# A change to a kernel

A Trainium2 kernel in raw Bass. Each change is traced through the code before it is run; then its result is given, and at the end why.

## The inputs

From the reference program:

~~~python
D_MODEL = 1024
BATCH = 1
SEQ = 256
DEPTH = 1
HEAD_DIM = 64
DIFF_WIDTH = D_MODEL // 2
DIFF_V_DIM = 2 * HEAD_DIM
N_DIFF_HEADS = DIFF_WIDTH // DIFF_V_DIM
MOBA_WIDTH = D_MODEL - DIFF_WIDTH
N_MOBA_HEADS = MOBA_WIDTH // HEAD_DIM
MIX_WIDTH = DIFF_WIDTH + MOBA_WIDTH
DQ_COLS = N_DIFF_HEADS * 2 * HEAD_DIM
DK_COLS = N_DIFF_HEADS * 2 * HEAD_DIM
DV_COLS = N_DIFF_HEADS * DIFF_V_DIM
MQ_COLS = N_MOBA_HEADS * HEAD_DIM
MK_COLS = N_MOBA_HEADS * HEAD_DIM
MV_COLS = N_MOBA_HEADS * HEAD_DIM
IN_WIDTH = DQ_COLS + DK_COLS + DV_COLS + MQ_COLS + MK_COLS + MV_COLS
Q_BLOCK = 128
MOBA_Q_BLOCK = 64
MOBA_BLOCK = 256
MOBA_TOPK = 3
N_BUCKETS = 32
MAX_DISTANCE = 128
N_BIAS_HEADS = N_DIFF_HEADS + N_MOBA_HEADS
N_GROUPS = 4
EXPERTS_PER_GROUP = 8
N_EXPERTS = N_GROUPS * EXPERTS_PER_GROUP
EXPERT_TOPK = 2
EXPERT_FF = D_MODEL // 2
EPS = 1e-6
NEG = -1e30
kernel_name = "hymba_diff_moba_hmoe_block"
_drawn_inputs = setup_inputs
def setup_inputs(seed: int = 0) -> dict:
    key = jax.random.key(seed)
    ks = jax.random.split(key, 24)
    f32 = jnp.float32
    nrm = lambda k, shape, s: jax.random.normal(k, shape, f32) * s
    gain = lambda k, shape: 1.0 + 0.05 * jax.random.normal(k, shape, f32)
    d = D_MODEL
    return {
        "x": nrm(ks[0], (BATCH, SEQ, d), 1.0),
        "c": nrm(ks[1], (BATCH, d), 1.0),
        "w_ada": nrm(ks[2], (DEPTH, d, 6 * d), 0.5 * d ** -0.5),
        "b_ada": nrm(ks[3], (DEPTH, 6 * d), 0.01),
        "pre_mix_gain": gain(ks[4], (DEPTH, d)),
        "post_mix_gain": gain(ks[5], (DEPTH, d)),
        "pre_ffn_gain": gain(ks[6], (DEPTH, d)),
        "post_ffn_gain": gain(ks[7], (DEPTH, d)),
        "w_in": nrm(ks[8], (DEPTH, d, IN_WIDTH), d ** -0.5),
        "lambda_q1": nrm(ks[9], (DEPTH, HEAD_DIM), 0.1),
        "lambda_k1": nrm(ks[10], (DEPTH, HEAD_DIM), 0.1),
        "lambda_q2": nrm(ks[11], (DEPTH, HEAD_DIM), 0.1),
        "lambda_k2": nrm(ks[12], (DEPTH, HEAD_DIM), 0.1),
        "diff_head_gain": gain(ks[13], (DEPTH, DIFF_V_DIM)),
        "w_out": nrm(ks[14], (DEPTH, MIX_WIDTH, d), MIX_WIDTH ** -0.5),
        "rel_bias": nrm(ks[15], (N_BUCKETS, N_BIAS_HEADS), 0.5),
        "w_group": nrm(ks[16], (DEPTH, d, N_GROUPS), d ** -0.5),
        "b_group": nrm(ks[17], (DEPTH, N_GROUPS), 0.01),
        "w_expert": nrm(ks[18], (DEPTH, d, N_EXPERTS), d ** -0.5),
        "b_expert": nrm(ks[19], (DEPTH, N_EXPERTS), 0.01),
        "w_gate": nrm(ks[20], (DEPTH, N_EXPERTS, d, EXPERT_FF), d ** -0.5),
        "w_up": nrm(ks[21], (DEPTH, N_EXPERTS, d, EXPERT_FF), d ** -0.5),
        "w_down": nrm(ks[22], (DEPTH, N_EXPERTS, EXPERT_FF, d), EXPERT_FF ** -0.5),
    }
def setup_inputs(seed=0):
    import zlib
    import numpy as np
    out = dict(_drawn_inputs(seed))
    spreads = {}
    factors = {'post_ffn_gain': 4.15,
     'lambda_q1': 8.0,
     'lambda_k1': 2.767,
     'b_group': 3.262,
     'b_expert': 2.959}
    for name, (base, spread) in spreads.items():
        noise = np.random.default_rng([zlib.crc32(name.encode()), seed]).standard_normal(out[name].shape)
        drawn = base * np.exp(spread * noise) if base else spread * noise
        out[name] = jnp.asarray(drawn.astype(out[name].dtype))
    for name, factor in factors.items():
        out[name] = (out[name] * factor).astype(out[name].dtype)
    return out
~~~

## The kernel

This version passes the check below. Parts that the changes do not touch are left out, as marked.

~~~python
import math
from contextlib import ExitStack
import concourse.bass as bass
from concourse import mybir
P = 128
SEQ, D = 256, 1024
TT = SEQ // P
DC = D // P
HEAD = 64
N_DIFF, N_MOBA = 4, 8
N_BIAS = N_DIFF + N_MOBA
PAIRS = N_DIFF + N_MOBA // 2
N_BUCKETS, MAX_DISTANCE = 32, 128
N_GROUPS, PER_GROUP = 4, 8
N_EXPERTS = N_GROUPS * PER_GROUP
FF = D // 2
FC = FF // P
EPS, NEG = 1e-6, -1e30
LAMBDA_INIT = 0.8 - 0.6 * math.exp(-0.3 * 0)
UW = 2048
RING = 12
UPE = 6
SPLITS = 4
SLOTS = 64
PASSES = SEQ // SLOTS
def prologue_units():
    units = [("ada", 0, k) for k in range(DC)]
    ada2 = [("ada", a, k) for a in (1, 2) for k in range(DC)]
    for b in range(6):
        units += [("win", b, 0), ("win", b, 1)]
        n = 3 if b < 4 else 2
        units += ada2[:n]
        ada2 = ada2[n:]
    return units + [("wout", u, 0) for u in range(4)]
UNITS = prologue_units()
BASE = len(UNITS)
UNIT_AT = {u: n for n, u in enumerate(UNITS)}
ADA_ORDER = [u for u in UNITS if u[0] == "ada"]
def slot_of(n):
    return n % RING
def uses_of(n):
    return n // RING + 1
def buckets():
    exact = N_BUCKETS // 2
    def bucket(d):
        if d < exact:
            return d
        return min(exact + int(math.log(d / exact) / math.log(MAX_DISTANCE / exact) * (N_BUCKETS - exact)),
                   N_BUCKETS - 1)
# ... lines 50 to 53 left out
        else:
            out.append([d, d, bucket(d)])
    return out
def build(nc, x, c, w_ada, b_ada, pre_mix_gain, post_mix_gain, pre_ffn_gain, post_ffn_gain, w_in,
          lambda_q1, lambda_k1, lambda_q2, lambda_k2, diff_head_gain, w_out, rel_bias,
          w_group, b_group, w_expert, b_expert, w_gate, w_up, w_down, out):
    f32, f32r, i32 = mybir.dt.float32, mybir.dt.float32r, mybir.dt.int32
    ALU, ACT, AX = mybir.AluOpType, mybir.ActivationFunctionType, mybir.AxisListType
    ctx = ExitStack()
    with ctx:
        def sb(name, shape, dt=f32, at=ctx):
            return at.enter_context(nc.sbuf_tensor(name, shape, dt))
        def sem(name):
            return ctx.enter_context(nc.semaphore(name))
        W, WL = [], []
        for slot in range(RING):
            with nc.sbuf_tensor(f"W{slot}", [P, UW], f32) as w:
                W.append(w)
            WL.append(sb(f"WL{slot}", [P, UW], f32r))
        X = sb("X", [P, TT, D])
        Hn = sb("Hn", [P, TT, D])
        G2 = sb("G2", [P, D])
        ident = sb("ident", [P, P])
        ones = sb("ones", [P, P])
        stack2 = sb("stack2", [P, SLOTS])
        before = sb("before", [P, P])
        slot_no = sb("slot_no", [P, 2 * SLOTS])
        num32 = sb("num32", [P, TT, N_EXPERTS])
        cT = sb("cT", [P, DC])
        cS = sb("cS", [P, DC])
        st = sb("st", [P, 64])
# ... lines 85 to 88 left out
        LE = N_EXPERTS + 1
        PG = sb("PG", [P, LE, 2, TT])
        posm = PG[:, :, 0, :].rearrange("p e t -> p t e")
        gates = PG[:, :, 1, :].rearrange("p e t -> p t e")
        cur = sb("cur", [P, 2, 2, TT])
        maxcnt = sb("maxcnt", [1, 1], i32)
        rt = sb("rt", [P, 10, TT, N_EXPERTS])
        logits = sb("logits", [P, TT, N_GROUPS + N_EXPERTS])
        early = ExitStack()
        MOD = sb("MOD", [P, 5 * D], at=early)
        MODG = sb("MODG", [P, D], at=early)
        gain = sb("gain", [P, 3, D], at=early)
        hT = sb("hT", [P, DC, SEQ], at=early)
        qkT = sb("qkT", [P, 16, SEQ], at=early)
        toe = sb("toe", [P, N_BIAS, SEQ], at=early)
        S = sb("S", [P, 2, 2, 3 * P], at=early)
        PT = sb("PT", [P, 2, 3 * P], at=early)
        tabT = sb("tabT", [N_BIAS, N_BUCKETS], at=early)
        line = sb("line", [N_BIAS, 3 * P], at=early)
        flip = sb("flip", [P, P], at=early)
        lams = sb("lams", [P, 4, HEAD], at=early)
        early.close()
        sq = MOD[:, 0:D]
        rs = MOD[:, D:2 * D]
        WH = sb("WH", [P, SPLITS, UW], f32r)
        HH = sb("HH", [P, TT, D], f32r)
        HL = sb("HL", [P, TT, D], f32r)
        XT = sb("XT", [P, DC, 2, SLOTS], f32r)
        GU = sb("GU", [P, 2 * FF])
        SG = sb("SG", [P, FC * SLOTS])
        HID = sb("HID", [P, FC, SLOTS])
        HT = sb("HT", [P, FC, 2, SLOTS], f32r)
        YH = sb("YH", [P, D], f32r)
        YL = sb("YL", [P, D], f32r)
        OH = sb("OH", [P, 2, TT, 2 * SLOTS])
        OR = sb("OR", [P, 2, TT, SLOTS], f32r)
        OG = sb("OG", [P, 2, TT, 2 * SLOTS])
        ST = sb("ST", [P, 2, SEQ], f32r)
        gcol = sb("gcol", [P, 2])
        junk = W[0][:, 0:D]
        PS = ctx.enter_context(nc.psum_tensor("PS", [P, 8, 512], f32))
        ACC = PS[:, 4:8, :].rearrange("p (t n) f -> p t (n f)", t=TT)
        line_dram = nc.dram_tensor("line_dram", [N_BIAS, 3 * P], f32).ap()
# ... lines 132 to 134 left out
        router_in, hgain_in, line_out, toe_in = (sem(n) for n in ("router_in", "hgain_in", "line_out", "toe_in"))
        mod_zero, consts, table_set, pool_step = (sem(n) for n in ("mod_zero", "consts", "table_set", "pool_step"))
        c_silu, toe_mm, toe_ready, mod_mm, mod_row = (sem(n) for n in ("c_silu", "toe_mm", "toe_ready", "mod_mm", "mod_row"))
        stat_sq, stat_std, stat_inv = sem("stat_sq"), sem("stat_std"), sem("stat_inv")
        h_ready, hT_mm, hT_ready = sem("h_ready"), sem("hT_mm"), sem("hT_ready")
# ... lines 140 to 143 left out
        out_mm, x2_ready, logit_mm, dve_step = (sem(n) for n in ("out_mm", "x2_ready", "logit_mm", "dve_step"))
        group_sub, group_exp, pair_sub, pair_exp = (sem(n) for n in ("group_sub", "group_exp", "pair_sub", "pair_exp"))
        routed, pos_mm, placed = (sem(n) for n in ("routed", "pos_mm", "placed"))
        hi_ready, lo_ready, split_used = sem("hi_ready"), sem("lo_ready"), sem("split_used")
        onehot_ready, prep_mm, gather_mm, scatT_ready, xt_ready = (
            sem(n) for n in ("onehot_ready", "prep_mm", "gather_mm", "scatT_ready", "xt_ready"))
        gu_read, gt_mm, silu_ready, hid_step, hid_ready, hh_ready, hl_ready = (
            sem(n) for n in ("gu_read", "gt_mm", "silu_ready", "hid_step", "hid_ready", "hh_ready", "hl_ready"))
        zero_ready, acc_zero = sem("zero_ready"), sem("acc_zero")
        yh_ready, yl_ready, scat_mm = sem("yh_ready"), sem("yl_ready"), sem("scat_mm")
        cur_ready, pass_shift, final_row, stored = sem("cur_ready"), sem("pass_shift"), sem("final_row"), sem("stored")
        block = ctx.enter_context(nc.Block())
        def by_pairs(eng, pair):
            pair(0)
            with eng.Fori(1, N_EXPERTS // 2) as i:
                pair(i)
        def all_passes(eng, one_pass):
            one_pass(0)
            most = eng.value_load(maxcnt[0:1, 0:1], min_val=0, max_val=SEQ)
            for p in range(1, PASSES):
                with eng.If(most > SLOTS * p):
                    one_pass(p)
        def experts_before(i, odd, p):
            return i * 2 + (odd + N_EXPERTS * p)
        def units_before(i, odd, p, u):
            return i * (2 * UPE) + (UPE * odd + u + N_EXPERTS * UPE * p)
        def turn_in_pass(i, odd):
            return odd if isinstance(i, int) else 2
        def ring_slot(odd, u):
            return slot_of(BASE + UPE * odd + u)
        def unit_source(e, u):
            if u < 4:
                w = (w_gate, w_up)[u // 2]
                v = w.rearrange("l e (h k p) f -> h (l e) p k f", p=P, h=2)[u % 2]
            else:
                v = w_down.rearrange("l e (h k p) f -> h (l e) p k f", p=P, h=2)[u - 4]
            return v[bass.ds(e, 1)].rearrange("a p k f -> p (a k) f")
        @block.sync
        def _(sp):
            def load(n, source):
                k = source.shape[1]
                sp.dma_start(W[slot_of(n)][:].rearrange("p (k f) -> p k f", k=k), source).then_inc(unit_in[slot_of(n)], 16)
            def wait_reader(n):
                kind, a, b = UNITS[n]
                if kind == "ada":
                    sp.wait_ge(ada_used, ADA_ORDER.index(UNITS[n]) + 1)
                elif kind == "win":
                    sp.wait_ge(win_used, a + 1)
                else:
                    sp.wait_ge(out_mm, TT)
# ... lines 194 to 221 left out
            for t in range(TT):
                sp.wait_ge(final_row, t + 1)
                sp.dma_start(out_v[:, t, :], Hn[:, t, :]).then_inc(stored, 16)
            sp.wait_ge(stored, 16 * TT)
        @block.gpsimd
        def _(pool):
            nc.gpsimd.memset(MOD[:], 0.0).then_inc(mod_zero, 1)
            nc.gpsimd.memset(MODG[:], 0.0).then_inc(mod_zero, 1)
            nc.gpsimd.memset(ones[:], 1.0).then_inc(pool_step, 1)
            nc.gpsimd.memset(epsb[:], EPS).then_inc(consts, 1)
            pool.wait_ge(pool_step, 1)
            nc.gpsimd.affine_select(out=ident[:], in_=ones[:], compare_op=ALU.is_equal, fill=0.0, base=0,
                                    pattern=[[-1, P]], channel_multiplier=1).then_inc(consts, 1)
            nc.gpsimd.affine_select(out=flip[:], in_=ones[:], compare_op=ALU.is_equal, fill=0.0, base=1 - P,
                                    pattern=[[1, P]], channel_multiplier=1).then_inc(consts, 1)
            nc.gpsimd.affine_select(out=before[:], in_=ones[:], compare_op=ALU.is_gt, fill=0.0, base=0,
                                    pattern=[[1, P]], channel_multiplier=-1).then_inc(consts, 1)
            nc.gpsimd.iota(slot_no[:], pattern=[[0, 2], [1, SLOTS]], base=0, channel_multiplier=0,
                           allow_small_or_imprecise_dtypes=True).then_inc(consts, 1)
            nc.gpsimd.iota(num32[:], pattern=[[0, TT], [1, N_EXPERTS]], base=-64, channel_multiplier=0,
                           allow_small_or_imprecise_dtypes=True).then_inc(consts, 1)
            pool.wait_ge(consts, 2)
            nc.gpsimd.tensor_tensor(stack2[:], ident[:, 0:SLOTS], ident[:, SLOTS:P], ALU.add).then_inc(consts, 1)
            nc.gpsimd.memset(line[:], NEG).then_inc(pool_step, 1)
            pool.wait_ge(pool_step, 2)
            pool.wait_ge(tab_in, 16)
            spread = buckets()
            for lo, hi, b in spread:
                nc.gpsimd.tensor_scalar(line[:, 255 - hi:256 - lo], ones[0:N_BIAS, 0:1].to_broadcast([N_BIAS, hi - lo + 1]),
                                        tabT[:, b:b + 1], None, ALU.mult).then_inc(table_set, 1)
            pool.wait_ge(table_set, len(spread))
            pool.dma_start(line_dram, line[:]).then_inc(line_out, 16)
            pool.wait_ge(line_out, 16)
            pool.dma_start(toe[:], bass.AP(line_dram.tensor, 0, [[1, P], [3 * P, N_BIAS], [1, SEQ]])).then_inc(toe_in, 16)
            def column(e, buf):
                nc.gpsimd.tensor_copy(cur[:, buf, :, :], PG[:, bass.ds(e, 1), :, :].rearrange("p e a t -> p (e a) t")).then_inc(cur_ready, 1)
            def prepare(e, buf, m, n):
                pool.wait_ge(cur_ready, m)
                if not isinstance(n, int) or n:
                    pool.wait_ge(onehot_ready, n * (3 * TT))
                column(e + 1, 1 - buf)
                for t in range(TT):
                    nc.gpsimd.tensor_scalar(OR[:, buf, t, :], slot_no[:, 0:SLOTS], cur[:, buf, 0, t:t + 1], None,
                                            ALU.is_equal).then_inc(onehot_ready, 1)
                    nc.gpsimd.tensor_scalar(OH[:, buf, t, :], slot_no[:], cur[:, buf, 0, t:t + 1], None,
                                            ALU.is_equal).then_inc(onehot_ready, 1)
                    nc.gpsimd.tensor_scalar(OG[:, buf, t, :], slot_no[:], cur[:, buf, 0, t:t + 1],
                                            cur[:, buf, 1, t:t + 1], ALU.is_equal, ALU.mult).then_inc(onehot_ready, 1)
            def one_pass(p):
                at = (N_EXPERTS + 1) * p
                if p == 0:
                    pool.wait_ge(placed, 1)
                else:
                    pool.wait_ge(pass_shift, p)
                    pool.wait_ge(prep_mm, N_EXPERTS * p)
                    pool.wait_ge(cur_ready, at)
                column(0, 0)
                prepare(0, 0, at + 1, N_EXPERTS * p)
                prepare(1, 1, at + 2, N_EXPERTS * p + 1)
                with pool.Fori(1, N_EXPERTS // 2) as i:
                    for odd in (0, 1):
                        n = experts_before(i, odd, p)
                        pool.wait_ge(prep_mm, n - 1)
                        prepare(i * 2 + odd, odd, i * 2 + (odd + 1 + at), n)
            all_passes(pool, one_pass)
        @block.scalar
        def _(act):
            def broadcast(row, n):
                return bass.AP(row.tensor, row.offset, [[0, P], [1, n]])
            with nc.allow_non_contiguous_dma(reason="small columns"):
# ... lines 292 to 300 left out
                for n, row in enumerate((lambda_q1, lambda_q2, lambda_k1, lambda_k2)):
                    act.dma_start(lams[:, n, :], broadcast(row, HEAD)).then_inc(lam_in, 16)
                act.dma_start(hgain[:], diff_head_gain.rearrange("l d -> d l")).then_inc(hgain_in, 16)
                act.dma_start(wr[:, :, 0:N_GROUPS], w_group[0].rearrange("(k p) n -> p k n", p=P)).then_inc(router_in, 16)
# ... lines 305 to 309 left out
            def root_mean(n, source, squares):
                nc.scalar.activation(squares, source, ACT.Square, accum_out=st[:, n:n + 1]).then_inc(stat_sq, 1)
                act.wait_ge(stat_sq, n + 1)
                nc.scalar.activation(st[:, n:n + 1], st[:, n:n + 1], ACT.Sqrt, bias=epsb[:], scale=1.0 / D).then_inc(stat_std, 1)
# ... lines 314 to 326 left out
            for b in range(6):
# ... lines 328 to 331 left out
                else:
                    chunk = {0: 0, 1: 4, 3: 8, 4: 12}[b]
                    nc.scalar.mul(qkT[:, chunk:chunk + 4, :], two.rearrange("p b (s t) -> p (b s) t", t=SEQ),
                                  HEAD ** -0.5 if b in (0, 3) else 1.0).then_inc(proj_ready, 1)
            act.wait_ge(mod_mm, 2)
            nc.scalar.copy(MOD[:, 3 * D:4 * D], PS[:, 6:8, :].rearrange("p b f -> p (b f)")).then_inc(mod_row, 1)
            act.wait_ge(lam_sum, 1)
            nc.scalar.activation(st[:, 10:12], st[:, 8:10], ACT.Exp).then_inc(lam_exp, 1)
            def exps(g):
                act.wait_ge(negmax, 2 * (g + 1))
                for m in range(2):
                    for t, cols in ((0, slice(0, P)), (1, slice(P, 3 * P))):
                        col = 16 + 8 * (g % 2) + 2 * t + m
                        nc.scalar.activation(S[:, g % 2, m, cols], S[:, g % 2, m, cols], ACT.Exp,
                                             bias=st[:, col:col + 1],
                                             accum_out=st[:, col + 4:col + 5]).then_inc(exp_ready, 1)
            exps(0)
            for g in range(PAIRS):
# ... lines 350 to 354 left out
                maps = 1 if g < N_DIFF else 2
                nc.scalar.copy(PT[:, 0:maps, :], PS[:, 4:4 + maps, 0:3 * P]).then_inc(pt_ready, 1)
                act.wait_ge(pv_mm, g + 1)
                nc.scalar.copy(hT[:, g, :], PS[:, 6 + g % 2, 0:SEQ]).then_inc(y_ready, 1)
                if g < N_DIFF:
                    nc.scalar.activation(sq[:, g * SEQ:(g + 1) * SEQ], PS[:, 6 + g % 2, 0:SEQ], ACT.Square).then_inc(y_ready, 1)
            act.wait_ge(sq_mm, 1)
            nc.scalar.activation(rs, PS[:, 0:2, :].rearrange("p b f -> p (b f)"), ACT.Sqrt, bias=epsb[:],
                                 scale=1.0 / (2 * HEAD)).then_inc(rms_ready, 1)
            act.wait_ge(out_mm, TT)
            for t in range(TT):
                root_mean(2 + t, ACC[:, t, :], Hn[:, t, :])
            for t in range(TT):
                act.wait_ge(x2_ready, t + 1)
                root_mean(4 + t, X[:, t, :], Hn[:, t, :])
            for g in range(4):
                act.wait_ge(hT_mm, 4 + g + 1)
                nc.scalar.copy(hT[:, 4 * (g % 2):4 * (g % 2) + 4, (g // 2) * P:(g // 2 + 1) * P],
                               PS[:, g, :].rearrange("p (k t) -> p k t", k=4)).then_inc(hT_ready, 1)
            act.wait_ge(group_sub, 1)
            nc.scalar.activation(rt[:, 0, :, 0:N_GROUPS], rt[:, 0, :, 0:N_GROUPS], ACT.Exp).then_inc(group_exp, 1)
            act.wait_ge(pair_sub, 1)
            nc.scalar.activation(st[:, 44:46], st[:, 44:46], ACT.Exp).then_inc(pair_exp, 1)
            act.wait_ge(pos_mm, 1)
            for t in range(TT):
                nc.scalar.copy(HH[:, t, :], Hn[:, t, :]).then_inc(hh_ready, 1)
            def one_pass(p):
                def split_high(i, odd, u):
                    n = units_before(i, odd, p, u)
                    ready = 16 * uses_of(BASE + UPE * odd + u) + 16 * (N_EXPERTS // 2) * p
                    act.wait_ge(unit_in[ring_slot(odd, u)], i * 16 + ready)
                    if turn_in_pass(i, odd) or u >= SPLITS or p:
                        act.wait_ge(split_used, n + (1 - SPLITS))
                    nc.scalar.copy(WH[:, (UPE * odd + u) % SPLITS, :], W[ring_slot(odd, u)][:]).then_inc(hi_ready, 1)
                def output_high(buf, units):
                    act.wait_ge(split_used, units)
                    nc.scalar.mul(YH[:], PS[:, 2:4, :].rearrange("p b f -> p (b f)"),
                                  gcol[:, buf:buf + 1]).then_inc(yh_ready, 1)
                def tokens(n):
                    act.wait_ge(gather_mm, n + 1)
                    nc.scalar.copy(XT[:].rearrange("p k a s -> p (k a s)"), PS[:, 2:4, :].rearrange("p b f -> p (b f)")).then_inc(xt_ready, 1)
                def gate_up(n):
                    act.wait_ge(split_used, n * UPE + 4)
                    nc.scalar.copy(GU[:], PS[:, 0:2, :].rearrange("p b f -> p (b f)")).then_inc(gu_read, 1)
                def silu(n):
                    act.wait_ge(gt_mm, n + 1)
                    nc.scalar.activation(SG[:], PS[:, 0, 0:FC * SLOTS], ACT.Silu).then_inc(silu_ready, 1)
                def slots(n, buf, used):
                    act.wait_ge(prep_mm, n + 1)
                    if used:
                        act.wait_ge(scat_mm, n - 1)
                    nc.scalar.copy(ST[:, buf, :], PS[:, 1, 0:SEQ]).then_inc(scatT_ready, 1)
                    nc.scalar.copy(gcol[:, buf:buf + 1], PS[:, 1, SEQ:SEQ + 1]).then_inc(scatT_ready, 1)
                def pair(i):
                    for odd in (0, 1):
                        n = experts_before(i, odd, p)
                        turn = turn_in_pass(i, odd)
                        split_high(i, odd, 0)
                        if turn:
                            gate_up(n - 1)
                        tokens(n)
                        if turn:
                            silu(n - 1)
                        split_high(i, odd, 1)
                        slots(n, odd, turn == 2 or p)
                        split_high(i, odd, 2)
                        if turn:
                            output_high(1 - odd, units_before(i, odd, p, 0))
                        for u in (3, 4, 5):
                            split_high(i, odd, u)
                by_pairs(act, pair)
                end = N_EXPERTS * (p + 1)
                gate_up(end - 1)
                silu(end - 1)
                output_high(1, UPE * end)
                act.wait_ge(scat_mm, end)
# ... lines 431 to 435 left out
        def _(dve):
            steps = [0]
            def link(ins):
                steps[0] += 1
                ins.then_inc(dve_step, 1)
                dve.wait_ge(dve_step, steps[0])
# ... lines 442 to 461 left out
            def inverse(n):
                dve.wait_ge(stat_std, n + 1)
                nc.vector.reciprocal(st[:, 48 + n:49 + n], st[:, n:n + 1]).then_inc(stat_inv, 1)
            def modulate(t, scale, shift, n):
                dve.wait_ge(stat_inv, n + 1)
                link(nc.vector.scalar_tensor_tensor(Hn[:, t, :], X[:, t, :], st[:, 48 + n:49 + n], scale, ALU.mult, ALU.mult))
                nc.vector.tensor_tensor(Hn[:, t, :], Hn[:, t, :], shift, ALU.add).then_inc(h_ready, 1)
# ... lines 469 to 480 left out
            link(nc.vector.tensor_tensor(lams[:, 0:2, :], lams[:, 0:2, :], lams[:, 2:4, :], ALU.mult))
            nc.vector.tensor_reduce(st[:, 8:10], lams[:, 0:2, :], AX.X, ALU.add).then_inc(lam_sum, 1)
            dve.wait_ge(lam_exp, 1)
            link(nc.vector.tensor_tensor(st[:, 12:13], st[:, 11:12], st[:, 10:11], ALU.subtract))
# ... lines 485 to 488 left out
            nc.vector.tensor_tensor(MOD[:, 2 * D:3 * D], PS[:, 4:6, :].rearrange("p b f -> p (b f)"), gain[:, 1, :],
                                    ALU.mult).then_inc(mod_row, 1)
            dve.wait_ge(mod_mm, 3)
            nc.vector.scalar_tensor_tensor(MOD[:, 4 * D:5 * D], PS[:, 0:2, :].rearrange("p b f -> p (b f)"), 1.0, gain[:, 2, :],
                                           ALU.add, ALU.mult).then_inc(mod_row, 1)
            nc.vector.tensor_tensor(G2[:], PS[:, 2:4, :].rearrange("p b f -> p (b f)"), G2[:], ALU.mult).then_inc(mod_row, 1)
            dve.wait_ge(toe_ready, 6)
            def scores(g):
# ... lines 497 to 512 left out
            def probabilities(g):
                dve.wait_ge(exp_ready, 4 * (g + 1))
                s0 = 16 + 8 * (g % 2)
                inv = 32 + 4 * (g % 2)
                link(nc.vector.reciprocal(st[:, inv:inv + 4], st[:, s0 + 4:s0 + 8]))
                if g < N_DIFF:
                    for t in range(2):
                        nc.vector.tensor_tensor(st[:, 40 + t:41 + t], st[:, inv + 2 * t + 1:inv + 2 * t + 2], st[:, 13:14], ALU.mult)
                    link(nc.vector.tensor_tensor(st[:, 42:43], st[:, 13:14], st[:, 13:14], ALU.mult))
                for t, cols in ((0, slice(0, P)), (1, slice(P, 3 * P))):
                    for m in range(2):
                        e = S[:, g % 2, m, cols]
                        r = st[:, inv + 2 * t + m:inv + 2 * t + m + 1]
                        if g < N_DIFF and m == 1:
                            r = st[:, 40 + t:41 + t]
# ... lines 528 to 542 left out
            yd = hT[:, 0:N_DIFF, :].rearrange("p h t -> p (h t)")
            nc.vector.scalar_tensor_tensor(yd, yd, hgain[:], rs, ALU.mult, ALU.mult).then_inc(ydiff_ready, 1)
            for t in range(TT):
                inverse(2 + t)
                dve.wait_ge(stat_inv, 3 + t)
                link(nc.vector.scalar_tensor_tensor(Hn[:, t, :], ACC[:, t, :], st[:, 50 + t:51 + t], MOD[:, 2 * D:3 * D],
                                                    ALU.mult, ALU.mult))
                nc.vector.tensor_tensor(X[:, t, :], X[:, t, :], Hn[:, t, :], ALU.add).then_inc(x2_ready, 1)
            for t in range(TT):
                inverse(4 + t)
                modulate(t, MOD[:, 4 * D:5 * D], MOD[:, 3 * D:4 * D], 4 + t)
            R = [rt[:, k, :, :] for k in range(10)]
            L = logits[:]
            G, E = L[:, :, 0:N_GROUPS], L[:, :, N_GROUPS:]
            g4 = lambda k: rt[:, k, :, 0:N_GROUPS]
            def spread(v, n):
                return v.rearrange("p (t o) -> p t o", o=1).to_broadcast([P, TT, n])
            def first_of(vals, most, k, n):
                a, b = rt[:, k, :, 0:n], rt[:, k + 1, :, 0:n]
                link(nc.vector.tensor_tensor(a, vals, spread(most, n), ALU.is_equal))
                link(nc.vector.tensor_tensor(b, a, num32[:, :, 0:n], ALU.mult))
                link(nc.vector.tensor_reduce(st[:, 46:48], b, AX.X, ALU.min))
                link(nc.vector.tensor_tensor(a, num32[:, :, 0:n], spread(st[:, 46:48], n), ALU.is_equal))
                return a
# ... lines 567 to 569 left out
            link(nc.vector.tensor_reduce(gm, G, AX.X, ALU.max))
            nc.vector.tensor_tensor(g4(0), G, spread(gm, N_GROUPS), ALU.subtract).then_inc(group_sub, 1)
            gsel = first_of(G, gm, 1, N_GROUPS)
            link(nc.vector.tensor_scalar(g4(3), gsel, -1.0, -NEG, ALU.add, ALU.mult))
# ... lines 574 to 580 left out
            link(nc.vector.tensor_reduce(m2, R[7], AX.X, ALU.max))
            nc.vector.tensor_tensor(d, m2, m1, ALU.subtract).then_inc(pair_sub, 1)
            o2 = first_of(R[7], m2, 8, N_EXPERTS)
            dve.wait_ge(group_exp, 1)
# ... lines 585 to 598 left out
            dve.wait_ge(pos_mm, 1)
            place = PS[:, 1, 0:TT * N_EXPERTS].rearrange("p (t n) -> p t n", t=TT)
            link(nc.vector.scalar_tensor_tensor(R[1], place, 1.0, R[0], ALU.add, ALU.mult))
            link(nc.vector.tensor_scalar(posm[:, :, 0:N_EXPERTS], R[1], -1.0, None, ALU.add))
            nc.vector.tensor_reduce(maxcnt[:], PS[0:1, 1, 64:64 + N_EXPERTS], AX.X, ALU.max).then_inc(placed, 1)
            nc.vector.memset(GU[:, 0:512], 0.0).then_inc(zero_ready, 1)
            dve.wait_ge(hh_ready, TT)
            for t in range(TT):
                nc.vector.tensor_tensor(HL[:, t, :], Hn[:, t, :], HH[:, t, :].bitcast(f32), ALU.subtract).then_inc(hl_ready, 1)
            def one_pass(p):
                if p:
                    dve.wait_ge(onehot_ready, 3 * TT * N_EXPERTS * p)
                    nc.vector.tensor_scalar(PG[:, :, 0, :], PG[:, :, 0, :], -float(SLOTS), None, ALU.add).then_inc(pass_shift, 1)
                def split_low(i, odd, u):
                    n = units_before(i, odd, p, u)
                    dve.wait_ge(hi_ready, n + 1)
                    nc.vector.tensor_tensor(WL[ring_slot(odd, u)][:], W[ring_slot(odd, u)][:],
                                            WH[:, (UPE * odd + u) % SPLITS, :].bitcast(f32), ALU.subtract).then_inc(lo_ready, 1)
                def output_low(buf, done):
                    dve.wait_ge(yh_ready, done)
                    nc.vector.scalar_tensor_tensor(YL[:], PS[:, 2:4, :].rearrange("p b f -> p (b f)"), gcol[:, buf:buf + 1],
                                                   YH[:].bitcast(f32), ALU.mult, ALU.subtract).then_inc(yl_ready, 1)
                def hidden(n):
                    whole = HID[:].rearrange("p k s -> p (k s)")
                    dve.wait_ge(silu_ready, n + 1)
                    nc.vector.tensor_tensor(HT[:, :, 0, :], SG[:].rearrange("p (k s) -> p k s", k=FC),
                                            PS[:, 0, FC * SLOTS:].rearrange("p (k s) -> p k s", k=FC), ALU.mult).then_inc(hid_step, 1)
                    nc.vector.tensor_tensor(whole, SG[:], PS[:, 0, FC * SLOTS:], ALU.mult).then_inc(hid_step, 1)
                    dve.wait_ge(hid_step, n * 2 + 2)
                    nc.vector.tensor_tensor(HT[:, :, 1, :], HID[:], HT[:, :, 0, :].bitcast(f32), ALU.subtract).then_inc(hid_ready, 1)
                def pair(i):
                    for odd in (0, 1):
                        n = experts_before(i, odd, p)
                        turn = turn_in_pass(i, odd)
                        if turn:
                            hidden(n - 1)
                        for u in (0, 1, 2):
                            split_low(i, odd, u)
                        if turn:
                            output_low(1 - odd, n)
                        for u in (3, 4, 5):
                            split_low(i, odd, u)
                by_pairs(dve, pair)
                hidden(N_EXPERTS * (p + 1) - 1)
                output_low(1, N_EXPERTS * (p + 1))
                dve.wait_ge(scat_mm, N_EXPERTS * (p + 1))
            all_passes(dve, one_pass)
            for t in range(TT):
                inverse(6 + t)
                dve.wait_ge(stat_inv, 7 + t)
                link(nc.vector.scalar_tensor_tensor(Hn[:, t, :], ACC[:, t, :], st[:, 54 + t:55 + t], G2[:], ALU.mult, ALU.mult))
                nc.vector.tensor_tensor(Hn[:, t, :], Hn[:, t, :], X[:, t, :], ALU.add).then_inc(final_row, 1)
        @block.tensor
        def _(pe):
            def arrived(unit):
                at = UNIT_AT[unit]
                pe.wait_ge(unit_in[slot_of(at)], 16 * uses_of(at))
            pe.wait_ge(consts, 7)
            pe.wait_ge(toe_in, 16)
            for b in range(6):
                nc.tensor.matmul(PS[:, b, :], flip[:], toe[:, 2 * b:2 * b + 2, :].rearrange("p h j -> p (h j)"),
                                 start=True, stop=True).then_inc(toe_mm, 1)
            def sum_rows(parts, first_bank):
                for b, part in enumerate(parts):
                    last = nc.tensor.matmul(PS[:, first_bank + b, :], ones[:], part, start=True, stop=True)
                last.then_inc(mod_mm, 1)
            def mod_parts(a):
                return [MOD[:, a * D + 512 * b:a * D + 512 * b + 512] for b in range(2)]
            pe.wait_ge(ada_used, DC)
            pe.wait_ge(toe_ready, 6)
            sum_rows(mod_parts(0) + mod_parts(1), 0)
            def transpose_h(first_h, bank):
                for t in range(TT):
                    pe.wait_ge(h_ready, first_h + t + 1)
                    for half in range(2):
                        for k in range(4):
                            last = nc.tensor.transpose(PS[:, bank + 2 * t + half, k * P:(k + 1) * P],
                                                       Hn[:, t, (4 * half + k) * P:(4 * half + k + 1) * P], ident[:])
                        last.then_inc(hT_mm, 1)
            transpose_h(0, 4)
            pe.wait_ge(hT_ready, 4)
# ... lines 680 to 718 left out
            def transpose_probabilities(g):
                pe.wait_ge(prob_ready, 4 * (g + 1))
                if g:
                    pe.wait_ge(pt_ready, g)
                for m in range(1 if g < N_DIFF else 2):
                    for n in range(3):
                        last = nc.tensor.transpose(PS[:, 4 + m, n * P:(n + 1) * P], S[:, g % 2, m, n * P:(n + 1) * P], ident[:])
                last.then_inc(pt_mm, 1)
# ... lines 727 to 782 left out
            E = N_EXPERTS
# ... lines 784 to 786 left out
            nc.tensor.matmul(PS[:, 1, 2 * E:3 * E], ones[:], m0, start=True, stop=False)
            nc.tensor.matmul(PS[:, 1, 2 * E:3 * E], ones[:], m1, start=False, stop=True).then_inc(pos_mm, 1)
            pe.wait_ge(placed, 1)
            pe.wait_ge(zero_ready, 1)
            for b in range(4):
                last = nc.tensor.matmul(PS[:, 4 + b, :], ones[:], GU[:, 0:512], start=True, stop=True)
            last.then_inc(acc_zero, 1)
            pe.wait_ge(hl_ready, TT)
            def one_pass(p):
                def gather(n, buf, turn):
                    pe.wait_ge(onehot_ready, (n + 1) * (3 * TT))
                    if turn == 2 or p:
                        pe.wait_ge(yl_ready, n - 1)
                    for k in range(DC):
                        for part, h in enumerate((HH, HL)):
                            c0 = (k % 4) * 2 * SLOTS + part * SLOTS
                            for t in range(TT):
                                last = nc.tensor.matmul(PS[:, 2 + k // 4, c0:c0 + SLOTS], h[:, t, k * P:(k + 1) * P],
                                                        OR[:, buf, t, :], start=(t == 0), stop=(t == TT - 1))
                    last.then_inc(gather_mm, 1)
                def transpose_gate_up(n):
                    pe.wait_ge(gu_read, n + 1)
                    for q in range(2 * FC):
                        last = nc.tensor.matmul(PS[:, 0, q * SLOTS:(q + 1) * SLOTS], GU[:, q * P:(q + 1) * P], stack2[:],
                                                start=True, stop=True)
                    last.then_inc(gt_mm, 1)
                def prepare(buf):
                    for t in range(TT):
                        nc.tensor.transpose(PS[:, 1, t * P:(t + 1) * P], OH[:, buf, t, :], ident[:])
                    for t in range(TT):
                        last = nc.tensor.matmul(PS[:, 1, SEQ:SEQ + 1], OG[:, buf, t, :], ones[:, 0:1],
                                                start=(t == 0), stop=(t == TT - 1))
                    last.then_inc(prep_mm, 1)
                def scatter(n, buf):
                    pe.wait_ge(yl_ready, n + 1)
                    for t in range(TT):
                        for half in range(2):
                            for y in (YH, YL):
                                last = nc.tensor.matmul(PS[:, 4 + 2 * t + half, :], ST[:, buf, t * P:(t + 1) * P],
                                                        y[:, half * 512:half * 512 + 512],
                                                        start=False, stop=True, skip_group_check=True)
                    last.then_inc(scat_mm, 1)
                def unit(n, at, outs):
                    for high in (True, False):
                        pe.wait_ge(hi_ready if high else lo_ready, n + 1)
                        w = WH[:, at % SPLITS, :] if high else WL[ring_slot(0, at)][:]
                        for q in range(4):
                            bank, lhsT, begin, end = outs(q, high)
                            last = nc.tensor.matmul(PS[:, bank, :], lhsT, w[:, q * 512:(q + 1) * 512],
                                                    start=begin, stop=end)
                    last.then_inc(split_used, 1)
                def gate_up(n, odd):
                    pe.wait_ge(xt_ready, n + 1)
                    pe.wait_ge(scatT_ready, n * 2 + 2)
                    for u in range(4):
                        def into(q, high):
                            k = 4 * (u % 2) + q
                            return (u // 2, XT[:, k, :, :].rearrange("p a s -> p (a s)"),
                                    k == 0 and high, k == DC - 1 and not high)
                        unit(n * UPE + u, UPE * odd + u, into)
                def down(n, odd):
                    pe.wait_ge(hid_ready, n + 1)
                    for u in (4, 5):
                        def into(q, high):
                            k = 2 * (u - 4) + q // 2
                            return (2 + q % 2, HT[:, k, :, :].rearrange("p a s -> p (a s)"),
                                    k == 0 and high, k == FC - 1 and not high)
                        unit(n * UPE + u, UPE * odd + u, into)
                def pair(i):
                    for odd in (0, 1):
                        n = experts_before(i, odd, p)
                        turn = turn_in_pass(i, odd)
                        gather(n, odd, turn)
                        if turn:
                            transpose_gate_up(n - 1)
                        prepare(odd)
                        if turn == 2:
                            scatter(n - 2, odd)
                        if turn:
                            pe.wait_ge(xt_ready, n + 1)
                            down(n - 1, 1 - odd)
                        gate_up(n, odd)
# ... lines 869 to 875 left out
_INS = ["x", "c", "w_ada", "b_ada", "pre_mix_gain", "post_mix_gain", "pre_ffn_gain", "post_ffn_gain", "w_in",
        "lambda_q1", "lambda_k1", "lambda_q2", "lambda_k2", "diff_head_gain", "w_out", "rel_bias",
        "w_group", "b_group", "w_expert", "b_expert", "w_gate", "w_up", "w_down"]
_OUT = ((1, 256, 1024), "float32")
def kernel(**inputs):
# ... lines 881 to 886 left out
    for name in _INS:
        a = _np.ascontiguousarray(inputs[name])
        arrays[f"in_{name}_dram"] = a
        args.append(nc.dram_tensor(f"in_{name}_dram", a.shape, _mybir.dt.from_np(a.dtype), kind="ExternalInput").ap())
    args.append(nc.dram_tensor("out_0_dram", _OUT[0], _mybir.dt.from_np(_np.dtype(_OUT[1])), kind="ExternalOutput").ap())
# ... lines 892 to 895 left out
~~~

## The check

Each version is built for the chip and then run in the instruction-level simulator with its race detector on. The run must end, and the outputs must be finite and agree with the reference within bounds. A version can fail by a data race, a semaphore race, a deadlock, NaN or inf, wrong values, a read of memory that it has not written, or a refusal by the build. The simulator fills memory that was never written with NaN and refuses most reads of bytes that still belong to an earlier tile.

## Change 1, to the kernel above

~~~diff
--- before.py
+++ after.py
@@ -57,7 +57,7 @@
 def build(nc, x, c, w_ada, b_ada, pre_mix_gain, post_mix_gain, pre_ffn_gain, post_ffn_gain, w_in,
           lambda_q1, lambda_k1, lambda_q2, lambda_k2, diff_head_gain, w_out, rel_bias,
           w_group, b_group, w_expert, b_expert, w_gate, w_up, w_down, out):
-    f32, f32r, i32 = mybir.dt.float32, mybir.dt.float32r, mybir.dt.int32
+    f32, f32r, bf16, i32 = mybir.dt.float32, mybir.dt.float32r, mybir.dt.bfloat16, mybir.dt.int32
     ALU, ACT, AX = mybir.AluOpType, mybir.ActivationFunctionType, mybir.AxisListType
     ctx = ExitStack()
     with ctx:
@@ -75,6 +75,7 @@
         G2 = sb("G2", [P, D])
         ident = sb("ident", [P, P])
         ones = sb("ones", [P, P])
+        ident16 = sb("ident16", [P, P], bf16)
         stack2 = sb("stack2", [P, SLOTS])
         before = sb("before", [P, P])
         slot_no = sb("slot_no", [P, 2 * SLOTS])
@@ -106,13 +107,12 @@
         tabT = sb("tabT", [N_BIAS, N_BUCKETS], at=early)
         line = sb("line", [N_BIAS, 3 * P], at=early)
         flip = sb("flip", [P, P], at=early)
-        lams = sb("lams", [P, 4, HEAD], at=early)
+        lams = PT[:, 0, 0:4 * HEAD].rearrange("p (n d) -> p n d", n=4)
         early.close()
         sq = MOD[:, 0:D]
         rs = MOD[:, D:2 * D]
         WH = sb("WH", [P, SPLITS, UW], f32r)
-        HH = sb("HH", [P, TT, D], f32r)
-        HL = sb("HL", [P, TT, D], f32r)
+        H3 = sb("H3", [P, 3, TT, D], bf16)
         XT = sb("XT", [P, DC, 2, SLOTS], f32r)
         GU = sb("GU", [P, 2 * FF])
         SG = sb("SG", [P, FC * SLOTS])
@@ -120,8 +120,7 @@
         HT = sb("HT", [P, FC, 2, SLOTS], f32r)
         YH = sb("YH", [P, D], f32r)
         YL = sb("YL", [P, D], f32r)
-        OH = sb("OH", [P, 2, TT, 2 * SLOTS])
-        OR = sb("OR", [P, 2, TT, SLOTS], f32r)
+        OH = sb("OH", [P, 2, TT, 2 * SLOTS], bf16)
         OG = sb("OG", [P, 2, TT, 2 * SLOTS])
         ST = sb("ST", [P, 2, SEQ], f32r)
         gcol = sb("gcol", [P, 2])
@@ -147,9 +146,10 @@
         hi_ready, lo_ready, split_used = sem("hi_ready"), sem("lo_ready"), sem("split_used")
         onehot_ready, prep_mm, gather_mm, scatT_ready, xt_ready = (
             sem(n) for n in ("onehot_ready", "prep_mm", "gather_mm", "scatT_ready", "xt_ready"))
-        gu_read, gt_mm, silu_ready, hid_step, hid_ready, hh_ready, hl_ready = (
-            sem(n) for n in ("gu_read", "gt_mm", "silu_ready", "hid_step", "hid_ready", "hh_ready", "hl_ready"))
-        zero_ready, acc_zero = sem("zero_ready"), sem("acc_zero")
+        gu_read, gt_mm, silu_ready, hid_step, hid_ready = (
+            sem(n) for n in ("gu_read", "gt_mm", "silu_ready", "hid_step", "hid_ready"))
+        zero_ready, acc_zero, xh_ready, part_ready, rest_ready, h3_ready = (
+            sem(n) for n in ("zero_ready", "acc_zero", "xh_ready", "part_ready", "rest_ready", "h3_ready"))
         yh_ready, yl_ready, scat_mm = sem("yh_ready"), sem("yl_ready"), sem("scat_mm")
         cur_ready, pass_shift, final_row, stored = sem("cur_ready"), sem("pass_shift"), sem("final_row"), sem("stored")
         block = ctx.enter_context(nc.Block())
@@ -241,6 +241,7 @@
             nc.gpsimd.iota(num32[:], pattern=[[0, TT], [1, N_EXPERTS]], base=-64, channel_multiplier=0,
                            allow_small_or_imprecise_dtypes=True).then_inc(consts, 1)
             pool.wait_ge(consts, 2)
+            nc.gpsimd.tensor_copy(ident16[:], ident[:]).then_inc(consts, 1)
             nc.gpsimd.tensor_tensor(stack2[:], ident[:, 0:SLOTS], ident[:, SLOTS:P], ALU.add).then_inc(consts, 1)
             nc.gpsimd.memset(line[:], NEG).then_inc(pool_step, 1)
             pool.wait_ge(pool_step, 2)
@@ -258,11 +259,9 @@
             def prepare(e, buf, m, n):
                 pool.wait_ge(cur_ready, m)
                 if not isinstance(n, int) or n:
-                    pool.wait_ge(onehot_ready, n * (3 * TT))
+                    pool.wait_ge(onehot_ready, n * (2 * TT))
                 column(e + 1, 1 - buf)
                 for t in range(TT):
-                    nc.gpsimd.tensor_scalar(OR[:, buf, t, :], slot_no[:, 0:SLOTS], cur[:, buf, 0, t:t + 1], None,
-                                            ALU.is_equal).then_inc(onehot_ready, 1)
                     nc.gpsimd.tensor_scalar(OH[:, buf, t, :], slot_no[:], cur[:, buf, 0, t:t + 1], None,
                                             ALU.is_equal).then_inc(onehot_ready, 1)
                     nc.gpsimd.tensor_scalar(OG[:, buf, t, :], slot_no[:], cur[:, buf, 0, t:t + 1],
@@ -371,13 +370,16 @@
                 act.wait_ge(hT_mm, 4 + g + 1)
                 nc.scalar.copy(hT[:, 4 * (g % 2):4 * (g % 2) + 4, (g // 2) * P:(g // 2 + 1) * P],
                                PS[:, g, :].rearrange("p (k t) -> p k t", k=4)).then_inc(hT_ready, 1)
+            for part in range(2):
+                for t in range(TT):
+                    if part:
+                        act.wait_ge(rest_ready, t + 1)
+                    nc.scalar.copy(H3[:, part, t, :], Hn[:, t, :]).then_inc(part_ready, 1)
             act.wait_ge(group_sub, 1)
             nc.scalar.activation(rt[:, 0, :, 0:N_GROUPS], rt[:, 0, :, 0:N_GROUPS], ACT.Exp).then_inc(group_exp, 1)
             act.wait_ge(pair_sub, 1)
             nc.scalar.activation(st[:, 44:46], st[:, 44:46], ACT.Exp).then_inc(pair_exp, 1)
             act.wait_ge(pos_mm, 1)
-            for t in range(TT):
-                nc.scalar.copy(HH[:, t, :], Hn[:, t, :]).then_inc(hh_ready, 1)
             def one_pass(p):
                 def split_high(i, odd, u):
                     n = units_before(i, odd, p, u)
@@ -392,7 +394,7 @@
                                   gcol[:, buf:buf + 1]).then_inc(yh_ready, 1)
                 def tokens(n):
                     act.wait_ge(gather_mm, n + 1)
-                    nc.scalar.copy(XT[:].rearrange("p k a s -> p (k a s)"), PS[:, 2:4, :].rearrange("p b f -> p (b f)")).then_inc(xt_ready, 1)
+                    nc.scalar.copy(XT[:, :, 0, :], PS[:, 2, :].rearrange("p (k s) -> p k s", k=DC)).then_inc(xh_ready, 1)
                 def gate_up(n):
                     act.wait_ge(split_used, n * UPE + 4)
                     nc.scalar.copy(GU[:], PS[:, 0:2, :].rearrange("p b f -> p (b f)")).then_inc(gu_read, 1)
@@ -403,7 +405,7 @@
                     act.wait_ge(prep_mm, n + 1)
                     if used:
                         act.wait_ge(scat_mm, n - 1)
-                    nc.scalar.copy(ST[:, buf, :], PS[:, 1, 0:SEQ]).then_inc(scatT_ready, 1)
+                    nc.scalar.copy(ST[:, buf, :], PS[:, 1, :].bitcast(bf16)[:, 0:SEQ]).then_inc(scatT_ready, 1)
                     nc.scalar.copy(gcol[:, buf:buf + 1], PS[:, 1, SEQ:SEQ + 1]).then_inc(scatT_ready, 1)
                 def pair(i):
                     for odd in (0, 1):
@@ -517,8 +519,7 @@
                 link(nc.vector.reciprocal(st[:, inv:inv + 4], st[:, s0 + 4:s0 + 8]))
                 if g < N_DIFF:
                     for t in range(2):
-                        nc.vector.tensor_tensor(st[:, 40 + t:41 + t], st[:, inv + 2 * t + 1:inv + 2 * t + 2], st[:, 13:14], ALU.mult)
-                    link(nc.vector.tensor_tensor(st[:, 42:43], st[:, 13:14], st[:, 13:14], ALU.mult))
+                        link(nc.vector.tensor_tensor(st[:, 40 + t:41 + t], st[:, inv + 2 * t + 1:inv + 2 * t + 2], st[:, 13:14], ALU.mult))
                 for t, cols in ((0, slice(0, P)), (1, slice(P, 3 * P))):
                     for m in range(2):
                         e = S[:, g % 2, m, cols]
@@ -551,6 +552,13 @@
             for t in range(TT):
                 inverse(4 + t)
                 modulate(t, MOD[:, 4 * D:5 * D], MOD[:, 3 * D:4 * D], 4 + t)
+            for t in range(TT):
+                dve.wait_ge(hT_mm, 4 + 2 * (t + 1))
+                dve.wait_ge(part_ready, t + 1)
+                nc.vector.tensor_tensor(Hn[:, t, :], Hn[:, t, :], H3[:, 0, t, :], ALU.subtract).then_inc(rest_ready, 1)
+            for t in range(TT):
+                dve.wait_ge(part_ready, TT + t + 1)
+                nc.vector.tensor_tensor(H3[:, 2, t, :], Hn[:, t, :], H3[:, 1, t, :], ALU.subtract).then_inc(h3_ready, 1)
             R = [rt[:, k, :, :] for k in range(10)]
             L = logits[:]
             G, E = L[:, :, 0:N_GROUPS], L[:, :, N_GROUPS:]
@@ -602,12 +610,9 @@
             link(nc.vector.tensor_scalar(posm[:, :, 0:N_EXPERTS], R[1], -1.0, None, ALU.add))
             nc.vector.tensor_reduce(maxcnt[:], PS[0:1, 1, 64:64 + N_EXPERTS], AX.X, ALU.max).then_inc(placed, 1)
             nc.vector.memset(GU[:, 0:512], 0.0).then_inc(zero_ready, 1)
-            dve.wait_ge(hh_ready, TT)
-            for t in range(TT):
-                nc.vector.tensor_tensor(HL[:, t, :], Hn[:, t, :], HH[:, t, :].bitcast(f32), ALU.subtract).then_inc(hl_ready, 1)
             def one_pass(p):
                 if p:
-                    dve.wait_ge(onehot_ready, 3 * TT * N_EXPERTS * p)
+                    dve.wait_ge(onehot_ready, 2 * TT * N_EXPERTS * p)
                     nc.vector.tensor_scalar(PG[:, :, 0, :], PG[:, :, 0, :], -float(SLOTS), None, ALU.add).then_inc(pass_shift, 1)
                 def split_low(i, odd, u):
                     n = units_before(i, odd, p, u)
@@ -618,6 +623,10 @@
                     dve.wait_ge(yh_ready, done)
                     nc.vector.scalar_tensor_tensor(YL[:], PS[:, 2:4, :].rearrange("p b f -> p (b f)"), gcol[:, buf:buf + 1],
                                                    YH[:].bitcast(f32), ALU.mult, ALU.subtract).then_inc(yl_ready, 1)
+                def tokens_low(n):
+                    dve.wait_ge(xh_ready, n + 1)
+                    nc.vector.tensor_tensor(XT[:, :, 1, :], PS[:, 2, :].rearrange("p (k s) -> p k s", k=DC),
+                                            XT[:, :, 0, :].bitcast(f32), ALU.subtract).then_inc(xt_ready, 1)
                 def hidden(n):
                     whole = HID[:].rearrange("p k s -> p (k s)")
                     dve.wait_ge(silu_ready, n + 1)
@@ -630,6 +639,7 @@
                     for odd in (0, 1):
                         n = experts_before(i, odd, p)
                         turn = turn_in_pass(i, odd)
+                        tokens_low(n)
                         if turn:
                             hidden(n - 1)
                         for u in (0, 1, 2):
@@ -653,7 +663,7 @@
             def arrived(unit):
                 at = UNIT_AT[unit]
                 pe.wait_ge(unit_in[slot_of(at)], 16 * uses_of(at))
-            pe.wait_ge(consts, 7)
+            pe.wait_ge(consts, 8)
             pe.wait_ge(toe_in, 16)
             for b in range(6):
                 nc.tensor.matmul(PS[:, b, :], flip[:], toe[:, 2 * b:2 * b + 2, :].rearrange("p h j -> p (h j)"),
@@ -791,18 +801,18 @@
             for b in range(4):
                 last = nc.tensor.matmul(PS[:, 4 + b, :], ones[:], GU[:, 0:512], start=True, stop=True)
             last.then_inc(acc_zero, 1)
-            pe.wait_ge(hl_ready, TT)
+            pe.wait_ge(h3_ready, TT)
             def one_pass(p):
                 def gather(n, buf, turn):
-                    pe.wait_ge(onehot_ready, (n + 1) * (3 * TT))
+                    pe.wait_ge(onehot_ready, (n + 1) * (2 * TT))
                     if turn == 2 or p:
                         pe.wait_ge(yl_ready, n - 1)
                     for k in range(DC):
-                        for part, h in enumerate((HH, HL)):
-                            c0 = (k % 4) * 2 * SLOTS + part * SLOTS
-                            for t in range(TT):
-                                last = nc.tensor.matmul(PS[:, 2 + k // 4, c0:c0 + SLOTS], h[:, t, k * P:(k + 1) * P],
-                                                        OR[:, buf, t, :], start=(t == 0), stop=(t == TT - 1))
+                        for t in range(TT):
+                            for part in range(3):
+                                last = nc.tensor.matmul(PS[:, 2, k * SLOTS:(k + 1) * SLOTS], H3[:, part, t, k * P:(k + 1) * P],
+                                                        OH[:, buf, t, 0:SLOTS], start=(t == 0 and part == 0),
+                                                        stop=(t == TT - 1 and part == 2))
                     last.then_inc(gather_mm, 1)
                 def transpose_gate_up(n):
                     pe.wait_ge(gu_read, n + 1)
@@ -812,7 +822,7 @@
                     last.then_inc(gt_mm, 1)
                 def prepare(buf):
                     for t in range(TT):
-                        nc.tensor.transpose(PS[:, 1, t * P:(t + 1) * P], OH[:, buf, t, :], ident[:])
+                        nc.tensor.transpose(PS[:, 1, :].bitcast(bf16)[:, t * P:(t + 1) * P], OH[:, buf, t, :], ident16[:])
                     for t in range(TT):
                         last = nc.tensor.matmul(PS[:, 1, SEQ:SEQ + 1], OG[:, buf, t, :], ones[:, 0:1],
                                                 start=(t == 0), stop=(t == TT - 1))
~~~

### Trace

1. The hunks, in order.
- `bf16` is added, and `ident16` (bf16, 256 bytes) joins the permanent buffers.
- `lams` becomes a view of `PT[:, 0, 0:256]`.
- `HH` and `HL` (8192 bytes each) are replaced by `H3 [P,3,TT,D]` in bf16, 3·2·1024·2 = 12288 bytes.
- `OH` becomes bf16 and `OR` goes.
- `hh_ready` and `hl_ready` go. `xh_ready`, `part_ready`, `rest_ready` and `h3_ready` come.
- Pool writes `ident16`; `prepare` now gives 2·TT increments of `onehot_ready`.
- ACT writes `H3` parts 0 and 1 after the router's `hT` copies and before `group_sub`. The `HH` copies behind `pos_mm` go.
- `tokens` writes the high half of `XT` from bank 2. `slots` reads bank 1 as bf16.
- `probabilities` links two more ops and drops the write of `st[:, 42:43]`.
- DVE subtracts part 0 from `Hn` in place, then writes `H3` part 2. `tokens_low` writes the low half of `XT`.
- PE waits for `consts` 8 and `h3_ready`, gathers three bf16 parts into bank 2, and transposes `OH` into a bf16 view of bank 1.

2. `lams` over `PT`. Who writes `PT`, and when? ACT's `nc.scalar.copy(PT[:, 0:maps, :], ...)` stands after `act.wait_ge(lam_sum, 1)`, and `lam_sum` is raised by the `tensor_reduce` that is the last printed read of `lams`. The view's 256 elements fit in the 384 of `PT[:, 0]`. The order holds on the printed lines.

3. `ident16`. Pool reads `ident` after `pool.wait_ge(consts, 2)`, the two being `epsb` and `ident`. Total increments: `epsb`, `ident`, `flip`, `before`, two iotas, `ident16`, `stack2` = 8, and PE waits for 8. So `ident16` is written before any transpose.

4. One-hot counts. TT = 2, so each expert gives OH, OG twice: 4 increments. `prepare` for n = 1 waits 4, gather n = 0 waits 4, gather n = 31 waits 128, and the pass shift waits 2·2·32·p = 128 at p = 1. All agree.

5. Gather in bank 2. Group k uses columns 64k to 64k+63, ending at 511 for k = 7. Each group opens with `start` only at t = 0, part 0 and closes at t = 1, part 2 before the next group opens, so the clearing of the bank's written bits harms no open group. Both operands are bf16. Reuse: gather(1) on the first turn follows `gate_up(0)`, which waited for `xt_ready` 1, so `tokens_low(0)` has read bank 2. Later turns wait `yl_ready`, as `output_low` also reads banks 2 and 3. Before `down` writes bank 2, `pe.wait_ge(xt_ready, n + 1)` stands. Nothing is left open there.

6. `XT` reuse. ACT overwrites the high half after `gather_mm` n+1; PE's matmuls complete in program order, by the Trainium skill's TensorE page, so `gate_up(n-1)` is done with `XT`. DVE's write follows `xh_ready`. Could `tokens_low(n)` ahead of `hidden(n-1)` deadlock? It needs ACT's `tokens(n)`, which follows `gate_up(n-1)` on `split_used` 6(n-1)+4. Those four units need `lo_ready` values DVE gave in the previous turn. No cycle.

7. Bank 1 as bf16. The transposes fill bf16 columns 0 to 255, bytes 0 to 511; the gate column is fp32 column 256, byte 1024. Runs are even and aligned, so the pairwise 2-byte writes land in place. ACT's bf16 read of PSUM is legal. The OG group comes after the transposes and clears bits, not data. This is sound.

8. `probabilities`. The links only add waits. A reader of `st[:, 42:43]` could stand in left-out lines; that is not decidable here.

9. `Hn` split values. DVE's `Hn[:, t, :]` subtract waits `hT_mm` 6 or 8, so PE's transposes of that half have completed, and `part_ready` t+1, so ACT has read it. ACT's part 1 waits `rest_ready` t+1. Part 2 waits `part_ready` 3 or 4. The values come out as three bf16 pieces.

10. Where does `H3` lie? `early.close()` releases the early buffers, so `WH` and `H3` take their bytes; this is the same reuse by which `WL` takes the bytes of `W`. Offsets from the early base: `MOD` 0–20480, `MODG` to 24576, `gain` to 36864, `hT` (8·256·4 = 8192) 36864–45056. Late: `WH` 4·2048·4 = 32768, so `H3` is 32768–45056. Part 0 covers 32768–36864, which is `gain[:, 2]`; part 1 covers 36864–40960, which is `hT[:, 0:4]`; part 2 covers 40960–45056, which is `hT[:, 4:8]`. `ident16` shifts both sides alike, and `lams` stood after `hT`.

11. Is `gain[:, 2]` dead at part 0? DVE read it for `MOD[:, 4 * D:5 * D]` before the attention, long before the `h_ready` that leads to `hT_mm` 8. Part 0 seems safe.

12. Is `hT` dead at parts 1 and 2? ACT has just filled it with the transposed router input, raising `hT_ready`; the router's logits are what it is filled for. The matmuls themselves are in the left-out PE lines, but they can only follow the `hT_ready` of g = 3, since both halves of the second row are needed. The earlier version wrote `HH` over `hT` only after `act.wait_ge(pos_mm, 1)`, and `pos_mm` follows routing, which follows the logits. That wait now stands after the new copies.

13. What holds the new writes? ACT's part 1 waits only `rest_ready`; that waits `hT_mm` (transposes) and `part_ready` (ACT itself). DVE's part 2 waits `part_ready` only. None of these is raised after the logit matmuls; `logit_mm` is not waited for in the new lines, and DVE's use of the logits comes later in its program. So ACT writes `hT[:, 0:4]`'s bytes and DVE writes `hT[:, 4:8]`'s while PE may still read them. This is unordered on every schedule, whichever comes first in time.

14. Weighing. The counts, PSUM layout and operands hold. The move of the `H3` writes ahead of `pos_mm`, onto the bytes of `hT` still to be read by the router's matmuls, leaves a pair of accesses without order. Wrong logits could follow, but the race detector should meet the overlap first. The forecast is a data race between PE's reads of `hT` and the writes of `H3` parts 1 and 2.

Verdict before the run: it fails with a data race (chance of passing: 6 in 100).

### Result

The version failed with a data race.

~~~text
RaceCondition: Single-core race (core 0)
WRITE(H3) without proper synchronization with prior op READ(hT) which is PE instruction #337, but this WRITE is only synchronized with PE instructions through #336.
Prior Instruction I-3200 :  PE Matmult wait:S[router_in]>=64 out=[dt.float32@PS_set:[[4096, 128], [1, 36]]] in=[dt.float32@wr_set:[[288, 128], [1, 36]], dt.float32@hT_set:[[2048, 128], [1, 128]]] start_tensor_calc=True stop_tensor_calc=False tile_size=(128, 128) tile_position=(0, 0) 
Current Instruction I-1082 : ACT TensorCopy wait:S[rest_ready]>=1 out=[dt.bfloat16@H3_set+2048:[[6144, 128], [1, 1024]]] in=[dt.float32@Hn_set:[[2048, 128], [1, 1024]]]  update:S[part_ready]++1
~~~

## Trying a fix

Steps 10, 12 and 13 found this: PE #337, the read of hT at I-3200 for the router, is unordered with ACT's H3 part 1 write I-1082. Placing H3 behind HT puts it on dead qkT and cures part 2 as well.

~~~diff
--- before.py
+++ after.py
@@ -113,5 +113,4 @@
         rs = MOD[:, D:2 * D]
         WH = sb("WH", [P, SPLITS, UW], f32r)
-        H3 = sb("H3", [P, 3, TT, D], bf16)
         XT = sb("XT", [P, DC, 2, SLOTS], f32r)
         GU = sb("GU", [P, 2 * FF])
@@ -119,4 +118,5 @@
         HID = sb("HID", [P, FC, SLOTS])
         HT = sb("HT", [P, FC, 2, SLOTS], f32r)
+        H3 = sb("H3", [P, 3, TT, D], bf16)
         YH = sb("YH", [P, D], f32r)
         YL = sb("YL", [P, D], f32r)
~~~

XT, GU, SG, HID and HT total 12288 bytes, so H3 moves to 45056–57344, inside qkT, and YH stays put. Attention is finished before hT_mm reaches 5. GU, SG, HID and HT now cover hT, but their first writes follow pos_mm; XT covers gain[:, 2] and its first write follows pos_mm too. The space total is unchanged. The remaining risk is a left-out reader of qkT or of st[:, 42:43], or a second hidden fault. Chance of passing: 83 in 100.

The patched version passed the check.

The run confirms that `H3` over the bytes of `qkT` leaves no race the check can find; the patched version was not run on a chip. Swapping the buffers' places cures the overlap and adds no wait. The early `H3` copies, and so the change's aim, are kept. That `qkT` has no later reader rests partly on left-out lines, and the pass supports it. Part 2's move was not tested alone.

## Why change 1 failed

The rule is that a write to reused bytes has to be ordered after every earlier access, read or write, to those bytes through the buffer that held them; here the access in question is a read. It comes from the check, and the overview page of the Trainium skill calls unsynchronised access by independent engines a real hazard, so a chip could compute wrong logits (not run). Before the change, `act.wait_ge(pos_mm, 1)` ahead of the `HH` copies protected these bytes.

The trace in hindsight. Steps 10, 12 and 13 decided it: the byte map, the lost shelter of `pos_mm`, and waits that reach only the transposes.

Step 12 has one unsupported reason: the matmuls "can only follow the `hT_ready` of g = 3". The matmul in the message reads 128 columns of chunk 0, which the copy for g = 0 fills; its own waits on `hT_ready` stand in left-out lines. The conclusion does not need it.

The second pair in step 13, DVE's part 2 over `hT[:, 4:8]`, is not named by the message; it is likely, and the patched version does not have it. Step 8's doubt about `st[:, 42:43]` is settled for the simulator by the pass.

To carry over. When writes to a buffer that reuses freed bytes move earlier in a program, map its bytes onto the old buffers and check that the remaining waits order the new writes after the last accesses to each, reads and writes.
